# A change to a kernel

A Trainium2 kernel in raw Bass for eight cores. Each change is traced through the code before it is run; then its result is given, and at the end why.

## The inputs

From the reference program:

~~~python
D_MODEL = 1024
BATCH = 1
SEQ = 512
DEPTH = 1
GDN_HEADS = 4
GDN_DK = 64
GDN_DV = 64
GDN_CONV = 4
GDN_CHUNK = 64
MOBA_HEADS = 4
MOBA_HD = 64
MOBA_BLOCK = 256
MOBA_TOPK = 3
MOBA_QCHUNK = 32
MLA_HEADS = 4
MLA_Q_LORA = 192
MLA_KV_LORA = 128
MLA_NOPE = 64
MLA_ROPE = 32
MLA_V = 64
MLA_QBLOCK = 128
ROPE_THETA = 10000.0
S5_GROUP = 16
S5_GROUPS = 16
S5_WIDTH = S5_GROUP * S5_GROUPS
S5_STATE = 64
D_FF = 2816
FFN_CONV = 3
EPS = 1e-6
GDN_W = GDN_HEADS * GDN_DV
MOBA_W = MOBA_HEADS * MOBA_HD
MLA_W = MLA_HEADS * MLA_V
D_MIX = GDN_W + MOBA_W + MLA_W + S5_WIDTH
SPLITS = (GDN_HEADS * GDN_DK, GDN_HEADS * GDN_DK, GDN_W, GDN_W, GDN_HEADS, GDN_HEADS,
          MOBA_W, MOBA_W, MOBA_W,
          MLA_Q_LORA, MLA_KV_LORA, MLA_ROPE,
          S5_WIDTH)
N_IN = sum(SPLITS)
kernel_name = 'hymba_style_hybrid_trunk'
~~~

The reference program's inputs, by name, type and shape, before any split over the cores:

~~~text
x: float32 [1, 512, 1024]
norm1_g: float32 [1, 1024]
w_in: float32 [1, 1024, 2408]
gdn_conv_w: float32 [1, 4, 768]
gdn_a_log: float32 [1, 4]
gdn_dt_bias: float32 [1, 4]
gdn_norm_g: float32 [1, 64]
mla_q_norm_g: float32 [1, 192]
mla_w_uq: float32 [1, 192, 384]
mla_kv_norm_g: float32 [1, 128]
mla_w_ukv: float32 [1, 128, 512]
s5_lam_re: float32 [1, 16, 64]
s5_lam_im: float32 [1, 16, 64]
s5_b_re: float32 [1, 16, 64, 16]
s5_b_im: float32 [1, 16, 64, 16]
s5_c_re: float32 [1, 16, 16, 64]
s5_c_im: float32 [1, 16, 16, 64]
s5_d: float32 [1, 16, 16]
s5_log_dt: float32 [1, 16]
s5_glu_w: float32 [1, 256, 256]
s5_glu_b: float32 [1, 256]
w_out: float32 [1, 1024, 1024]
norm2_g: float32 [1, 1024]
ffn_w_up: float32 [1, 1024, 5632]
ffn_conv_w: float32 [1, 3, 5632]
ffn_w_down: float32 [1, 2816, 1024]
final_norm_g: float32 [1024]
~~~

## The kernel

This version passes the check below. Parts that the changes do not touch are left out, as marked.

~~~python
import math
from contextlib import ExitStack
import numpy as np
import concourse.bass as bass
from concourse import mybir
F32 = mybir.dt.float32
BF16 = mybir.dt.bfloat16
ALU = mybir.AluOpType
ACT = mybir.ActivationFunctionType
AX = mybir.AxisListType
CORES = 8
RING = 3
STRIP = 64
P = 128
L = 512
OWN = L // CORES
HALO = 2
WIN = OWN + HALO
W0 = L - WIN
PAD = WIN
D = 1024
KD = D // P
H = 4
HD = 64
PAIRS = H // 2
CH = 64
NCH = L // CH
QC = 2
QT = QC * CH
CONV = 4
QW = QT + CONV
LEVELS = 6
QLORA, KVLORA, ROPE, MLA_QK = 192, 128, 32, 96
G, GW, NS = 16, 16, 64
ST = G * NS // P
PROBS = 3
BLK = 4
DFF = 2816
JF = DFF // P
UPG = JF // 2
EPS = 1e-6
BIG = 1e30
ROUND = 1.5 * 2.0 ** 23
TWO_PI = (6.28125, 1.9350051879882812e-3, 3.0199159819567529e-7)
A_Q, A_K, A_V, A_Z, A_A, A_B, M_Q, M_K, M_V, C_Q, C_KV, C_KR, S_U = (
    0, 256, 512, 768, 1024, 1028, 1032, 1288, 1544, 1800, 1992, 2120, 2152)
MIX_ORDER = [6, 7, 2, 3, 4, 5, 0, 1]
FILL = ["bt", "lt0", "lt1", "lt2", "lt3", "uA", "uB", "z 0", "mk0", "z 1", "mk1", "su", "cq", "horner 0", "bu 0",
        "css", "zm", "bu 1", "kvss", "cqn 0", "scan 0", "mlaq", "mlak0", "mlak1", "y 0", "gelu 0",
        "mlavA", "mlavB", "glu 0", "glu 1", "score 0", "score 1", "diag 0", "score 2", "diag 1"]
LEAD = 0
PACE = (0.0, 0.114, 0.339, 0.424, 0.552, 0.625, 0.714, 0.803, 1.0)
CONSTS = [("ident", P), ("zeros", HALO), ("istack", CH), ("blockones", P), ("dmask", CH), ("level", LEVELS * CH),
          ("selbc", 2 * P), ("seltok", 16), ("scanmask", L), ("steps", P), ("ropec", L), ("ropes", L), ("bmask", 2),
          ("mask", L)]
CO, _at = {}, 0
for _n, _w in CONSTS:
    CO[_n] = _at
    _at += _w
CONST_COLS = _at
VECS = [("n1", KD), ("n2", KD), ("conv", CONV * 6), ("qn", 2), ("kvn", 1), ("glub", 2), ("sd", 2), ("gn", 1), ("lre", ST),
        ("lim", ST), ("ldt", ST), ("dtb", 1), ("alog", 1), ("sign", 1), ("taps", 3 * 2 * JF), ("b", 2 * ST * GW), ("c", 2 * ST * GW)]
VO, _at = {}, 0
for _n, _w in VECS:
    VO[_n] = _at
    _at += _w
VEC_COLS = _at
UNIT = 4 * D
IN_UNITS = 6
U_TOK, U_LATE = 2, 5
U_OUT0 = IN_UNITS
U_FFN0 = U_OUT0 + 2
DPU = 4
DOWNS = -(-JF // DPU)
FFN_ORDER = [("up", 0), ("up", 1)]
for _n in range(DOWNS):
    FFN_ORDER += [("up", _g) for _g in (2 * _n + 2, 2 * _n + 3) if _g < UPG] + [("down", _n)]
UNITS = U_FFN0 + len(FFN_ORDER)
WARM = 3
WUQ, WUKV, WGLU = 2 * D, 3 * D, 3 * D + 512
def constants(core):
    c = np.zeros((P, CONST_COLS), np.float32)
    def put(name, a):
        c[:a.shape[0], CO[name]:CO[name] + a.shape[1]] = a
    r = np.arange(P)
    j, i = r[:, None] % CH, np.arange(CH)[None, :]
    put("ident", np.eye(P, dtype=np.float32))
    put("istack", (j == i).astype(np.float32))
    put("blockones", (r[:, None] // HD == r[None, :] // HD).astype(np.float32))
    put("dmask", np.where(i >= j, 0.0, -BIG).astype(np.float32))
    for l in range(LEVELS):
        s = 1 << l
        m = (j > i) & (i // (2 * s) == j // (2 * s)) & (i // s != j // s)
        c[:, CO["level"] + CH * l:CO["level"] + CH * (l + 1)] = m
    for p in range(PAIRS):
        for a in range(2):
            h = 2 * p + a
            for base in (0, 32):
                c[base + h, CO["selbc"] + P * p + HD * a:CO["selbc"] + P * p + HD * (a + 1)] = 1.0
            for q in range(4):
                c[32 * q + h, CO["seltok"] + 8 * a + 2 * q + p] = 1.0
    put("scanmask", np.broadcast_to((np.arange(L) % CH != 0).astype(np.float32), (P, L)))
    put("steps", np.broadcast_to(np.arange(P, 0, -1).astype(np.float32), (P, P)))
    start = OWN * (core + 1) - L
    freq = np.float32(10000.0) ** (-np.arange(0, ROPE, 2, dtype=np.float32) / np.float32(ROPE))
    ang = np.maximum(np.arange(start, start + L), 0).astype(np.float32)[None, :] * freq.astype(np.float32)[:, None]
    cos, sin = np.cos(ang).astype(np.float32), np.sin(ang).astype(np.float32)
    put("ropec", np.tile(np.concatenate([cos, cos]), (4, 1)))
    put("ropes", np.tile(np.concatenate([-sin, sin]), (4, 1)))
    put("bmask", (r[:, None] // NS == np.arange(2)[None, :]).astype(np.float32))
    key, query = np.arange(L)[None, :], (W0 + np.arange(WIN))[:, None]
    real = (key + start >= 0) | (query + start < 0)
    put("mask", np.where((key <= query) & real, 0.0, -BIG).astype(np.float32))
    return c
def vectors(a):
    v = np.zeros((P, VEC_COLS), np.float32)
    def put(name, arr, row=0, col=0):
        v[row:row + arr.shape[0], VO[name] + col:VO[name] + col + arr.shape[1]] = arr
# ... lines 119 to 126 left out
    put("gn", np.tile(a["gdn_norm_g"][0][:, None], (2, 1)))
# ... lines 128 to 133 left out
    put("sign", -np.ones((H, 1), np.float32), row=96)
    put("taps", a["ffn_conv_w"][0].reshape(3 * 2 * JF, P).T)
    for r, name in enumerate(("s5_b_re", "s5_b_im")):
        b = a[name][0].reshape(ST, 2, NS, GW).transpose(1, 2, 0, 3).reshape(P, ST * GW)
        put("b", b, col=ST * GW * r)
    for r, name in enumerate(("s5_c_re", "s5_c_im")):
        b = a[name][0].reshape(ST, 2, GW, NS).transpose(1, 3, 0, 2).reshape(P, ST * GW)
        put("c", b, col=ST * GW * r)
    return v
def weight_units(a):
    w_in, u = a["w_in"][0], np.zeros((UNITS, P, UNIT), np.float32)
    def cols(at, n, width=P):
        t = np.zeros((KD, P, width), np.float32)
        t[:, :, :n] = w_in[:, at:at + n].reshape(KD, P, n)
        return t.transpose(1, 0, 2).reshape(P, KD * width)
# ... lines 149 to 155 left out
    both = np.concatenate([w_in[:, M_V:M_V + 256], w_in[:, S_U:S_U + 256]], 1)
    u[U_TOK] = both.reshape(KD, P, 512).transpose(1, 0, 2).reshape(P, UNIT)
    u[3] = np.concatenate(half(M_K) + half(S_U), 1)
    u[4] = np.concatenate(half(A_Z) + half(M_Q), 1)
# ... lines 160 to 169 left out
    for n in range(2):
        u[U_OUT0 + n] = out[4 * n:4 * n + 4].transpose(1, 0, 2).reshape(P, UNIT)
    up = a["ffn_w_up"][0].reshape(KD, P, 2, UPG, 256)
    up = up.transpose(3, 1, 0, 2, 4).reshape(UPG, P, UNIT)
    down = np.zeros((DPU * DOWNS, P, D), np.float32)
    down[:JF] = a["ffn_w_down"][0].reshape(JF, P, D)
    down = down.reshape(-1, DPU, P, D).transpose(0, 2, 1, 3).reshape(-1, P, UNIT)
    for i, (part, n) in enumerate(FFN_ORDER):
        u[U_FFN0 + i] = (up if part == "up" else down)[n]
    return u
_INS = ["x", "norm1_g", "w_in", "gdn_conv_w", "gdn_a_log", "gdn_dt_bias", "gdn_norm_g", "mla_q_norm_g",
# ... lines 181 to 183 left out
def hybrid_core(nc, a):
    ctx = ExitStack()
    with ctx:
        def sb(name, shape, dt=F32):
            return ctx.enter_context(nc.sbuf_tensor(name, shape, dt))
        def sem(name):
            return ctx.enter_context(nc.semaphore(name))
        def sems(name):
            return [sem(f"{name}{p}") for p in range(PAIRS)]
        const = sb("const", [P, CONST_COLS])
        vec = sb("vec", [P, VEC_COLS])
        ring = sb("ring", [P, RING, UNIT])
        hT = sb("hT", [P, KD, PAD + L])
        rstd = sb("rstd", [P, L])
# ... lines 198 to 211 left out
        GDN = 4 * 2 * L + 3 * L + 2 * 2 * QT
# ... lines 213 to 228 left out
        BC = 2 * ST * 2 * GW
# ... lines 230 to 250 left out
        conv = [magz[:].rearrange("p s t -> p (s t)")[:, 4 * OWN * b:4 * OWN * b + 4 * OWN].rearrange("p (m t) -> p m t", m=4)
                for b in range(2)]
        g_all = gkv[:].rearrange("p j t -> p (j t)")[:, 0:JF * OWN].rearrange("p (j t) -> p j t", j=JF)
        rstd_row = gate[:, 0, :]
        def frame(k, first=0, n=L):
            return hT[:, k, PAD + first:PAD + first + n]
        blocks_of, stack_of = [], []
        for p in range(PAIRS):
# ... lines 259 to 265 left out
            BLOCKED = at
# ... lines 267 to 274 left out
            s["vnew"] = gk[p][:, 2 * QT:3 * QT].rearrange("p (c v) -> p c v", c=QC)
            blocks_of.append(b)
            stack_of.append(s)
        k0_raw = stack_of[0]["U"].rearrange("p c i -> p (c i)")
        rA, rB = (mov[0:4].rearrange("p b n -> p (b n)")[:, L * n:L * n + L] for n in range(2))
        gate_arg, gate_log = (mov[0:100].rearrange("p b n -> p (b n)")[64:100, L * n:L * n + L] for n in range(2))
        rC, rD = (utok[0:4].rearrange("p b n -> p (b n)")[:, L * n:L * n + L] for n in range(2))
        squares = s5buf[:, 0:KD * L].rearrange("p (k t) -> p k t", k=KD)
        power = s5buf[:, 0:S5T].rearrange("p (r s t) -> p r s t", r=2, s=ST)
        tmp = s5buf[:, S5T:S5T + 4 * ST * WIN]
        prod = tmp.rearrange("p (m s t) -> p m s t", m=4, s=ST)
        zprod = tmp[:, 0:4 * L].rearrange("p (m s b c) -> p m s b c", m=4, s=ST // 2, b=BLK)
        rotated = s5buf[:, 0:2 * ST * WIN].rearrange("p (r n) -> p r n", r=2)
        apart = s5buf[:, 2 * ST * WIN:3 * ST * WIN].rearrange("p (f m t) -> p f m t", f=2, m=4)
        rot4 = rotated.rearrange("p r (s t) -> p r s t", s=ST)
        late = hT[:].rearrange("p k t -> p (k t)")
        k96 = late[0:MLA_QK, 0:H * L].rearrange("p (h t) -> p h t", h=H)
        mlav = late[:, H * L:H * L + D].rearrange("p (b n) -> p b n", b=BLK)
        prob = [late[0:WIN, H * L + D + L * b:H * L + D + L * b + L] for b in range(PROBS)]
        ropet = utok[:].rearrange("p b n -> p (b n)").rearrange("p (m t) -> p m t", m=2)
        x2T = utok[:].rearrange("p b n -> p (b n)")[:, 0:KD * WIN].rearrange("p (k t) -> p k t", k=KD)
        junk = mov[:].rearrange("p b n -> p (b n)")
        x2_squares = junk[:, 0:KD * WIN].rearrange("p (k t) -> p k t", k=KD)
        gain = rstd
        y_sb = gkv[:].rearrange("p j t -> p (j t)")[:, JF * OWN:JF * OWN + L]
        slots = [[ring[:, r, :]] for r in range(RING)] + [[late[:, 0:UNIT]], [rot[:], s5w[:, 0:2 * D]]]
        slots += [[arena[:, UNIT * n:UNIT * n + UNIT]] for n in range(4)]
        S_FRAME, S_S5, S_GDN, S_S5BUF = RING, RING + 1, RING + 2, RING + 5
        FFN_SLOTS = [S_S5, S_S5BUF, U_LATE % RING, S_GDN, S_GDN + 1, S_GDN + 2, S_FRAME, U_OUT0 % RING,
                     (U_OUT0 + 1) % RING]
        ps = ctx.enter_context(nc.psum_tensor("ps", [P, 8 * L], F32))
        def bank(b, n=L, at=0):
            return ps[:, b * L + at:b * L + at + n]
        both_parts = ps[:, 4 * L:8 * L].rearrange("p (h q c a i) -> p h q c a i", h=2, q=PAIRS, c=NCH // 2, a=2)
        beta_k = utok[:].rearrange("p b n -> p (b n)").rearrange("p (c a i) -> p c a i", c=NCH, a=2)
        YT = ps[0:CH, 2 * L:4 * L].rearrange("p (c n) -> p c n", c=NCH)
        WB = ps[:, 2 * L:4 * L]
        s_x = [sem(f"frame_loaded{k}") for k in range(KD)]
        s_const, s_vec, s_win, s_gain, s_store = (sem(n) for n in (
            "constants_loaded", "vectors_loaded", "window_loaded", "gain_loaded", "stored"))
        slot_loaded = [sem(f"weights_loaded{s}") for s in range(RING + 6)]
        first_loaded = [sem(f"first_tile_loaded{m}") for m in range(3)]
        tile_done = sem("tile_in_psum")
        side_done, side_used = ({n: sem(f"{n}_{what}") for n in ("qss", "tok")} for what in ("in_psum", "used"))
        tile_used = [sem(f"tile_used{b}") for b in range(2)]
        act_step, dve_step, pool_step = sem("scalar_step"), sem("vector_step"), sem("pool_step")
        cleared, identity_set, blocks_clear, pad_clear, masks16 = (sem(n) for n in (
            "constants_set", "identity_set", "blocks_cleared", "pad_cleared", "bf16_masks_ready"))
        s_n1, sq_ready, sq_added, gained, raw_used, rms_ps, rstd_ready, h_ready, k0_conv = (sem(n) for n in (
            "gain1_loaded", "squares", "squares_added", "frame_times_gain", "unnormed_used", "square_sums", "rstd_ready",
            "h_ready", "k0_convolved"))
        conv0, silu_done, row_act, row_dve = (sem(n) for n in (
            "conv_first_tap", "silu_done", "rows_by_scalar", "rows_by_vector"))
        qsq, q_ready = sem("q_squares"), sem("q_normed")
        pre_ps, pre_act, pre_dve, late_ps, late_act, late_dve = (sems(n) for n in (
            "operands_in_psum", "operands_by_scalar", "operands_by_vector", "outputs_in_psum", "outputs_by_scalar",
            "outputs_by_vector"))
        K_NORMED, DECAY_ARG, BETA_K, LT_DONE, KW_KD_DONE, ATT_DONE, BETA_V = range(1, 8)
        K_SUMS, GAMMA, BETA, KK, KQ, V_TOKENS = range(1, 7)
        K_SQUARES, K_FACTOR, G_LAST, G_EXP, K_HALF, K_BLOCKS, DECAY = range(1, 8)
        U_W, W_T, TRANSITIONS, W_STATE, O_PS, O_T = range(1, 7)
        U_DONE, W_DONE, WT_DONE, PT_DONE, O_SQUARES, O_FACTOR = range(1, 7)
        V_NEW, O_SUMS, O_HALF, O_NORMED, MIXED = range(1, 6)
        GATE_LOGS, GAMMAS, LAST_LESS_GAMMA, BETA_DECAY = range(1, 5)
        qd_ready, vbd_ready, m1_ps, m1_ready, x_ready, yt_ps, invT_ready, m2_ps, kv_ps, state_ready = (sems(n) for n in (
            "qd_blocks", "v_blocks", "m1_ps", "m1_ready", "inverse", "inverse_transposed", "inverse_blocks", "m2_ps",
            "state_ps", "state_ready"))
        z_ready = sem("z_silu_ready")
        (s5_act, s5_dve, mag_ready, rot_ready, power_ready, bbd_ready, ct_ready, z_ps, z_used, zred_ready,
         bu_ps, rot_prod, rot_sum, apart_ready, unrot, xs_ready, y_ps, yd_ready, gelu_ready, glu_ps, glu_sig, s5mix,
         magz_ready) = (sem(n) for n in (
            "s5_by_scalar", "s5_by_vector", "decay_powers", "rotations", "powers", "b_blocks", "c_blocks",
            "block_states_ps", "block_states_used", "block_states", "bu_ps", "rotated_products",
            "rotated_sums", "inputs_apart", "unrotated_products", "states_ready", "y_ps", "y_plus_d", "gelu", "glu_ps",
            "glu_gate", "s5_mixed", "scan_decay"))
        (cq_fac, kv_fac, cq_ready, kv_ready, q_copied, krot, kcopy) = (
            sem(n) for n in ("cq_factor", "ckv_factor", "cq_normed", "ckv_normed", "mla_q_copied", "rope_key",
                             "rope_key_copied"))
        sc_ps, sc_max, p_exp, diag_ready, pT_ps, pT_ready, pv_done, attmix = (sem(n) for n in (
            "scores", "scores_max", "prob_exp", "norm_diagonal", "prob_transposed", "probT_ready", "pv_done",
            "attention_mixed"))
        out_done, x2_ready, x2_sq, h2_ready = (sem(n) for n in ("out_product", "x2_ready", "x2_squares", "h2_ready"))
        up_done, up_scaled, up_tap, up_mid, up_conv, up_silu, g_ready, row_ps, row_ready, down_done = (
            sem(n) for n in ("up_in_psum", "up_scaled", "up_first_tap", "up_second_tap", "up_conv_done", "up_silu", "g_ready",
                             "norm_row_ps", "norm_row_ready", "down_done"))
        x3_sq, x3_sum, x3_fac, y_ready = (sem(n) for n in ("x3_squares", "x3_sums", "x3_factor", "out_ready"))
        def C(name, w=None, lo=0, hi=P, off=0):
            return const[lo:hi, CO[name] + off:CO[name] + off + (w or dict(CONSTS)[name])]
        def V(name, col=0, n=1, lo=0, hi=P):
            return vec[lo:hi, VO[name] + col:VO[name] + col + n]
        ident, istack = C("ident"), C("istack")
        S = lambda k: s5p[:, k, :]
        def blocks(t, c):
            return t[:, c].rearrange("p a i -> p (a i)")
        def flat(t):
            return t.rearrange("p c i -> p (c i)")
        def half(t, e):
            return t[HD * e:HD * e + HD]
        def ps3(b, n=NCH, at=0):
            return bank(b, n * CH, at).rearrange("p (c i) -> p c i", c=n)
        PARTS = {n: 8 for n in ("misc", "k0", "v0", "k1", "v1", "ckv", "mk0", "mk1", "mvA", "mvB", "uA", "uB")}
        PARTS.update(q=2, su=2, zm=4, cq=2)
        SUB = {"misc": (0, 0), "k0": (0, 1), "v0": (0, 2), "k1": (0, 3), "v1": (1, 0), "q": (1, 1), "ckv": (1, 3),
               "mk0": (3, 0), "mk1": (3, 1), "su": (3, 2), "zm": (4, 0), "cq": (5, 0)}
        SILU = ["k0", "v0", "q", "k1", "v1"]
        SIDE = {"qss": 2, "tok": 3}
        def done(name):
            return (side_done[name], 1) if name in SIDE else (tile_done, TN[name] + 1)
        def used(name):
            return (side_used[name], 1) if name in SIDE else (tile_used[TN[name] % 2], TN[name] // 2 + 1)
        def tile_bank(name):
            return SIDE[name] if name in SIDE else TN[name] % 2
        slot_of = [u % RING if u < U_FFN0 else FFN_SLOTS[(u - U_FFN0) % len(FFN_SLOTS)] for u in range(UNITS)]
        turn = [slot_of[:u + 1].count(slot_of[u]) for u in range(UNITS)]
        def loaded(u):
            return slot_loaded[slot_of[u]], 16 * len(slots[slot_of[u]]) * turn[u]
        def slot(u):
            return slots[slot_of[u]][0]
        def weights_at(u, at, n):
            pieces = slots[slot_of[u]]
            piece, at = divmod(at, UNIT // len(pieces))
            return pieces[piece][:, at:at + n]
        def tile(name):
            return [("proj", (name, i)) for i in range(PARTS.get(name, 1))] + [("evac", name)]
        def steps(plan):
            out = []
            for name in plan:
                out += [(name.split()[0], int(name.split()[1]))] if " " in name else tile(name)
            return out
        def chain(p):
            levels = [(s, (p, l)) for l in range(1, LEVELS) for s in ("m1", "m2")]
            return ([("gkk", p), ("gkq", p), ("gv", p), ("m1", (p, 0))] + levels + [("yt", p), ("guw", p), ("gpt", p)]
                    + [("rec", (p, c)) for c in range(NCH - 1)] + [("gws", p), ("gfin", p), ("gout", p), ("gfac", p), ("gouT", p)])
        def woven(main, fill):
            out, n = [], 0
            for m, step in enumerate(main):
                out.append(step)
                part, rest = divmod((m + 1) / len(main) * (len(PACE) - 1), 1)
                part = int(part)
                share = PACE[part] + rest * (PACE[min(part + 1, len(PACE) - 1)] - PACE[part])
                upto = round(len(fill) * share)
                out += fill[n:upto]
                n = upto
            return out
        def side_by_side(first, second):
            out = []
            for m in range(max(len(first), len(second))):
                out += first[m:m + 1] + second[m:m + 1]
            return out
        ORDER = [("rms", 0)] + tile("misc")[:8] + [("s5coef", 0), ("rmssum", 0), ("evac", "misc"), ("norm", 0), ("rows", 0)]
        ORDER += tile("k0") + [("rows", 1)] + tile("v0") + [("rows", 2), ("s5tab", 0)] + tile("q")
        ORDER += [("rows", 3), ("silu", "k0"), ("silu", "v0"), ("silu", "q"), ("identity", 0)] + tile("k1") + tile("tok")
        ORDER += [("s5bar", 0)] + tile("v1")[:4] + [("gnorm", 0)] + tile("v1")[4:6] + tile("qss")[:1] + tile("v1")[6:]
# ... lines 428 to 448 left out
        OUTS = [arg for step, arg in ORDER if step == "out"]
        TILES = [arg for step, arg in ORDER if step == "evac" and arg not in SIDE]
        TN = {n: i for i, n in enumerate(TILES)}
        UNIT_FREE = {0: [done("k1")], 1: [done("ckv")], 2: [done("uB")], 3: [done("su")], 4: [done("zm")],
                     5: [done("mlavB"), (glu_ps, 2)]}
        for n in range(2):
            UNIT_FREE[U_OUT0 + n] = [(out_done, max(i + 1 + (i == KD - 1) for i, k in enumerate(OUTS) if k // 4 == n))]
        for i, (part, n) in enumerate(FFN_ORDER):
            UNIT_FREE[U_FFN0 + i] = [(up_done if part == "up" else down_done, n + 1)]
        def slot_free(u):
            if turn[u] > 1:
                return UNIT_FREE[max(v for v in range(u) if slot_of[v] == slot_of[u])]
            first = {S_FRAME: [(pv_done, 2 * H)], S_S5: [(y_ps, 1)], S_S5BUF: [(y_ps, 1)]}
            first.update({S_GDN + n: [(late_dve[p], MIXED) for p in range(PAIRS)] for n in range(3)})
            return first.get(slot_of[u], [])
        def head_of(u):
            return u // H, u % H
        SCALE = (HD ** -0.5, MLA_QK ** -0.5)
        wide_free = {}
        last = None
        count = [0, 0]
        for step, arg in ORDER:
            key = (step, arg)
            if step == "m1" and arg[1] or step == "yt":
                p = arg if step == "yt" else arg[0]
                wide_free[key] = last
                count[p] += 2
                last = (invT_ready[p], count[p])
            elif step == "guw":
                wide_free[key] = last
                last = (late_act[arg], W_DONE)
            elif step == "gpt":
                wide_free[key] = last
                last = (late_act[arg], PT_DONE)
        block = ctx.enter_context(nc.Block())
        @block.sync
        def _(sp):
            sp.dma_start(n1[:], a["vectors"][:, 0:KD]).then_inc(s_n1, 16)
            for k in range(KD):
                sp.dma_start(frame(k), a["frame"][k]).then_inc(s_x[k], 16)
                if k == 0:
                    sp.dma_start(slot(0)[:, 0:D], a["weights"][0][:, 0:D]).then_inc(first_loaded[0], 16)
            sp.dma_start(vec[:], a["vectors"]).then_inc(s_vec, 16)
            for m in range(1, 3):
                sp.dma_start(slot(0)[:, D * m:D * m + D], a["weights"][0][:, D * m:D * m + D]).then_inc(first_loaded[m], 16)
            sp.dma_start(const[:], a["constants"]).then_inc(s_const, 16)
            sp.dma_start(slot(0)[:, 3 * D:], a["weights"][0][:, 3 * D:]).then_inc(loaded(0)[0], 16)
            for u in range(1, UNITS):
                for s, n in slot_free(u):
                    sp.wait_ge(s, n)
                if u == U_FFN0:
                    sp.wait_ge(krot, 1)
                    sp.dma_start(x2T.rearrange("p k t -> p (k t)"), a["window"]).then_inc(s_win, 16)
                pieces = slots[slot_of[u]]
                n = UNIT // len(pieces)
                for i, piece in enumerate(pieces):
                    m = n if u < UNITS - 1 else min(n, D * (JF - DPU * (DOWNS - 1)) - n * i)
                    if m > 0:
                        sp.dma_start(piece[:, 0:m], a["weights"][u][:, n * i:n * i + m]).then_inc(loaded(u)[0], 16)
                if u == U_FFN0 + len(FFN_SLOTS):
                    sp.wait_ge(kv_ready, 1)
                    for hf in range(2):
                        sp.dma_start(gain[OWN * hf:OWN * hf + OWN, :],
                                     a["gain"][:, L * hf:L * hf + L].broadcast_to([OWN, L])).then_inc(s_gain, 16)
            sp.wait_ge(y_ready, 1)
            for hf in range(2):
                sp.dma_start(a["out"][:, L * hf:L * hf + L], y_sb[OWN * hf:OWN * hf + OWN, :]).then_inc(s_store, 16)
            sp.wait_ge(s_store, 32)
        @block.tensor
        def _(pe):
            def mm(out, lhsT, rhs, start=True, stop=True):
                return pe.matmul(out, lhsT, rhs, start=start, stop=stop)
            def strips(out, lhsT, rhs, start=True, stop=True):
                for at in range(0, lhsT.shape[-1], STRIP):
                    ins = mm(out[at:at + STRIP], lhsT[:, at:at + STRIP], rhs, start, stop)
                return ins
            def weights_of(name):
                if name in ("misc", "k0", "v0"):
                    pe.wait_ge(first_loaded[SUB[name][1]], 16)
                elif name in SUB:
                    pe.wait_ge(*loaded(SUB[name][0]))
                elif name in ("mvA", "mvB", "uA", "uB"):
                    pe.wait_ge(*loaded(U_TOK))
            def project(name, i):
                b, ins = tile_bank(name), None
                if i == 0:
                    weights_of(name)
                    if name not in SIDE and TN[name] >= 2:
                        pe.wait_ge(*used(TILES[TN[name] - 2]))
                if name in ("misc", "k0", "v0", "k1", "v1", "ckv", "mk0", "mk1"):
                    u, sub = SUB[name]
                    if name == "misc":
                        pe.wait_ge(gained, i + 1)
                    if name == "v0":
                        pe.wait_ge(h_ready, i + 1)
                    ins = mm(bank(b), slot(u)[:, D * sub + P * i:D * sub + P * i + P], frame(i), i == 0, i == KD - 1)
                    if name == "k0" and i < KD - 1:
                        ins.then_inc(raw_used, 1)
                elif name in ("mvA", "mvB", "uA", "uB"):
# ... lines 548 to 551 left out
                    for k in (k0, k0 + 1):
                        ins = mm(bank(b, 256, 256 * (m % 2)), frame(k, first, P),
                                 slot(U_TOK)[:, 512 * k + col:512 * k + col + 256], k == 0, k == KD - 1)
                elif name in ("q", "su", "zm", "cq"):
                    u, sub = SUB[name]
                    n, m_rows = (QW, P) if name == "q" else (WIN, QLORA - P if name == "cq" and i else P)
                    for k in range(KD):
                        w = slot(u)[:, D * (sub + i) + P * k:D * (sub + i) + P * k + m_rows]
                        ins = strips(bank(b, n, n * i)[0:m_rows], w, frame(k, L - n, n), k == 0, k == KD - 1)
                elif name == "qss":
# ... lines 562 to 588 left out
                elif name == "mlaq":
                    pe.wait_ge(cq_ready, 2)
                    for m in range(4):
                        w = slot(U_LATE)[:, WUQ + P * m:WUQ + P * m + P]
                        w1 = slot(U_LATE)[0:64, WUQ + 512 + P * m:WUQ + 512 + P * m + P]
                        strips(bank(b, WIN, WIN * m), w, cq[:, 0], True, False)
                        ins = strips(bank(b, WIN, WIN * m), w1, cq[0:64, 1], False, True)
                elif name in ("mlak0", "mlak1"):
                    pe.wait_ge(kv_ready, 1)
                    m = WUKV + P * int(name[-1])
                    ins = mm(bank(b), slot(U_LATE)[:, m:m + P], ckv[:])
                else:
                    for m in range(2):
                        t = 2 * (name == "mlavB") + m
                        ins = mm(bank(b, 256, 256 * m), ckv[:, P * t:P * t + P],
                                 slot(U_LATE)[:, WUKV + 256:WUKV + 512])
                if i == PARTS.get(name, 1) - 1:
                    ins.then_inc(done(name)[0], 1)
            def inverse_transposed(p, l, key):
                s = stack_of[p]
                pe.wait_ge(x_ready[p], l + 1)
                if wide_free[key]:
                    pe.wait_ge(*wide_free[key])
                for c in range(NCH):
                    ins = pe.transpose(YT[:, c, :], s["X"][:, c], ident)
                ins.then_inc(yt_ps[p], 1)
            def col(p, c, w=CH, at=0):
                return bank(4 + p, w, at + w * c)
            mixed = {6: (s5mix, 1), 7: (s5mix, 2), 0: (late_dve[0], MIXED), 1: (late_dve[1], MIXED)}
            mixed.update({2 + pr: (attmix, pr + 1) for pr in range(4)})
            for step, arg in ORDER:
# ... lines 620 to 777 left out
                elif step == "glu" and arg == 0:
                    pe.wait_ge(gelu_ready, 2)
                    pe.wait_ge(*loaded(U_LATE))
                    for f in range(2):
                        w = slot(U_LATE)[:, WGLU + P * f:WGLU + P * f + P]
                        w1 = slot(U_LATE)[:, WGLU + 256 + P * f:WGLU + 256 + P * f + P]
                        strips(bank(7, WIN, WIN * f), w, su[:, 0], True, False)
                        strips(bank(7, WIN, WIN * f), w1, su[:, 1], False, True).then_inc(glu_ps, 1)
                elif step == "out":
# ... lines 787 to 789 left out
                    pe.wait_ge(*mixed[k])
                    pe.wait_ge(*loaded(U_OUT0 + arg // 4))
                    for m in range(KD):
                        w = slot(U_OUT0 + arg // 4)[:, D * (arg % 4) + P * m:D * (arg % 4) + P * m + P]
                        ins = strips(bank(2 + m // 4, WIN, WIN * (m % 4)), w, mix[:, k],
                                     arg == OUTS[0] and m % 4 == 0, arg == OUTS[-1] and m % 4 == 3)
# ... lines 796 to 814 left out
                    if m == 0:
                        r = slice(HD * (h % 2), HD * (h % 2) + HD)
                        q_, k_ = moq[r, h // 2], mok[r, h // 2]
                    else:
                        q_, k_ = q96[:, h], k96[:, h]
                    mm(bank(6 + u % 2)[0:WIN], q_, k_, True, False)
                    mm(bank(6 + u % 2)[0:WIN], ident16[:], mask16[:], False, True).then_inc(sc_ps, 1)
                elif step == "pt":
                    u = arg
                    pe.wait_ge(diag_ready, u + 1)
                    if u == 0:
                        pe.wait_ge(*used(TILES[-2]))
                        pe.wait_ge(*used(TILES[-1]))
                    else:
                        pe.wait_ge(pT_ready, u)
                    for k in range(BLK):
                        ins = strips(bank(0, WIN, WIN * k), prob[u % PROBS][:, P * k:P * k + P], diag[:, u % PROBS])
                    ins.then_inc(pT_ps, 1)
                elif step == "pv":
                    u = arg
                    m, h = head_of(u)
                    e, pr = h % 2, u // 2
                    pe.wait_ge(pT_ready, u + 1)
                    if u == 0:
                        pe.wait_ge(*used("mvB"))
                    if u == H:
                        pe.wait_ge(*used("mlavB"))
                    if pr and e == 0:
                        pe.wait_ge(attmix, pr)
                    v_ = mov if m == 0 else mlav
                    out = bank(1, WIN)[HD * e:HD * e + HD]
                    for k in range(BLK):
                        ins = mm(out, v_[:, k, HD * h:HD * h + HD], probT[:, u % 2, k], k == 0, k == BLK - 1)
                    ins.then_inc(pv_done, 1)
            pe.wait_ge(h2_ready, 2)
            def up_group(g, u):
                pe.wait_ge(*loaded(u))
                if g == 1:
                    pe.wait_ge(x2_sq, 1)
                    for k in range(KD):
                        ins = mm(bank(6, WIN), ones[:], x2_squares[:, k], k == 0, k == KD - 1)
                    ins.then_inc(row_ps, 1)
                if g >= 2:
                    pe.wait_ge(up_scaled, g - 1)
                for m in range(4):
                    for k in range(KD):
                        ins = strips(bank(4 + g % 2, WIN, WIN * m), weights_at(u, L * k + P * m, P), h2T[:, k],
                                     k == 0, k == KD - 1)
                ins.then_inc(up_done, 1)
            def halves(lhsT, rhs, start, stop):
                for hf in range(2):
                    ins = mm(bank(0)[OWN * hf:OWN * hf + OWN], lhsT, rhs[hf], start, stop)
                return ins
            def down_part(n, u):
                pe.wait_ge(*loaded(u))
                if n == 0:
                    for k in range(4):
                        for hf in range(2):
                            mm(bank(0, P, P * k)[OWN * hf:OWN * hf + OWN], x2T[:, 4 * hf + k, HALO:WIN], ident, k == 0, False)
                for j in range(DPU * n, min(DPU * n + DPU, JF)):
                    if j % 2 == 0:
                        pe.wait_ge(g_ready, j // 2 + 1)
                    ins = halves(g_all[:, j], [weights_at(u, D * (j % DPU) + L * hf, L) for hf in range(2)], False,
                                 j == JF - 1)
                ins.then_inc(down_done, 1)
            for i, (part, n) in enumerate(FFN_ORDER):
                (up_group if part == "up" else down_part)(n, U_FFN0 + i)
            pe.wait_ge(x3_sq, 1)
            for hf in range(2):
                ins = mm(bank(1, 1)[OWN * hf:OWN * hf + OWN], istack, stat[:, 2:3])
            ins.then_inc(x3_sum, 1)
        @block.scalar
        def _(act):
            chain_n = [0]
            def link(ins):
                chain_n[0] += 1
                ins.then_inc(act_step, 1)
                act.wait_ge(act_step, chain_n[0])
            def use_ln_exp():
                act.preload_act_table_set("natural_log_exp_and_others")
            use_ln_exp()
            act.wait_ge(cleared, 5)
            def inverse_blocks(p):
                for e in range(2):
                    act.activation(half(blocks_of[p]["Y"], e)[:, :, e, :], YT[:, :, CH * e:CH * e + CH],
                                   ACT.Copy).then_inc(invT_ready[p], 1)
            conv_n, mask_done = 0, False
            for step, arg in ORDER:
                if step == "s5coef":
                    act.wait_ge(s_vec, 16)
                    act.activation(S(2), V("ldt", n=ST), ACT.Exp).then_inc(s5_act, 1)
                    act.wait_ge(s5_dve, 1)
                    act.activation(S(9), S(3), ACT.Exp).then_inc(s5_act, 1)
# ... lines 908 to 1128 left out
            def tile_of(g, m):
                return m // 2 * JF + 2 * g + m % 2
            for g in range(UPG):
                act.wait_ge(up_scaled, g + 1)
                if g >= 2:
                    act.wait_ge(g_ready, g - 1)
                for m in range(4):
                    act.activation(conv[g % 2][:, m], up_sb[g % 2][:, m, HALO:WIN], ACT.Copy,
                                   scale=V("taps", 2 * 2 * JF + tile_of(g, m))).then_inc(up_tap, 1)
                act.wait_ge(up_conv, 4 * g + 2)
                act.activation(conv[g % 2][:, 0:2], conv[g % 2][:, 0:2], ACT.Silu).then_inc(up_silu, 1)
            use_ln_exp()
            act.wait_ge(down_done, DOWNS)
            act.activation(junk[:, 0:L], bank(0), ACT.Square, accum_out=stat[:, 2:3]).then_inc(x3_sq, 1)
            act.wait_ge(x3_sum, 1)
# ... lines 1144 to 1146 left out
        def _(dve):
            chain_n = [0]
            def link(ins):
                chain_n[0] += 1
                ins.then_inc(dve_step, 1)
                dve.wait_ge(dve_step, chain_n[0])
            def taps(dst, b, at, col, name):
                for tap, back in ((2, 1), (1, 2), (0, 3)):
                    n = dst.shape[1]
                    skip = max(0, back - at)
                    src = k0_raw[:, 0:n - skip] if name == "k0" else bank(b, n - skip, at + skip - back)
                    ins = dve.scalar_tensor_tensor(dst[:, skip:], src,
                                                   V("conv", 6 * tap + col), dst[:, skip:], ALU.mult, ALU.add)
                    if back < 3:
                        link(ins)
                return ins
            def tokc(q, p, e=None):
                v = tok[:] if e is None else tok[64 * e:64 * e + 64]
                return v[:, :, q, p:p + 1].broadcast_to([P if e is None else 64, NCH, CH])
            conv_n = 0
            for step, arg in ORDER:
                if step == "s5coef":
                    dve.wait_ge(s_vec, 16)
                    dve.tensor_scalar(S(0), V("lre", n=ST), -1e-4, None, ALU.min)
                    link(dve.tensor_copy(S(1), V("lim", n=ST)))
                    dve.wait_ge(s5_act, 1)
# ... lines 1173 to 1177 left out
                    for part in TWO_PI:
                        link(dve.scalar_tensor_tensor(S(6), S(5), -part, src, ALU.mult, ALU.add))
                        src = S(6)
                    link(dve.tensor_scalar(S(6), S(6), math.pi, -math.pi, ALU.min, ALU.max))
                    link(dve.scalar_tensor_tensor(S(16), S(6), -1.0, S(6), ALU.mult, ALU.max))
                    dve.tensor_scalar(S(16), S(16), -1.0, math.pi / 2, ALU.mult, ALU.add).then_inc(s5_dve, 1)
# ... lines 1184 to 1289 left out
                elif step == "gates":
# ... lines 1291 to 1298 left out
                    dve.scalar_tensor_tensor(s["DT"], s["DT"], 0.0, C("dmask").unsqueeze(1).broadcast_to([P, NCH, CH]),
                                             ALU.min, ALU.add).then_inc(pre_dve[p], 1)
                    dve.wait_ge(pre_dve[p], K_NORMED)
                    dve.wait_ge(pre_ps[p], BETA)
# ... lines 1303 to 1383 left out
                elif step == "z":
# ... lines 1385 to 1387 left out
                    mine = slice(ST // 2 * arg, ST // 2 * arg + ST // 2)
                    for m, (zi, bi) in enumerate(((0, 0), (1, 1), (0, 1), (1, 0))):
                        z = bank(6 + zi).rearrange("p (s b c) -> p s b c", s=ST // 2, b=BLK)
                        coef = bbd[:, bi, mine].rearrange("p s g c -> p s (g c)").unsqueeze(2).broadcast_to(
# ... lines 1392 to 1398 left out
                elif step == "bu":
# ... lines 1400 to 1403 left out
                    bu = [bank(6 + r, ST // 2 * WIN).rearrange("p (s t) -> p s t", t=WIN) for r in range(2)]
                    for m, (r, t) in enumerate(((0, rotc), (1, rots), (0, rots), (1, rotc))):
                        ins = dve.tensor_tensor(prod[:, m, mine], bu[r], t[:, mine, 0:WIN], ALU.mult)
                    ins.then_inc(rot_prod, 1)
                elif step == "scan":
# ... lines 1409 to 1413 left out
                    link(ins)
                    for m, (r, t) in enumerate(((0, rotc), (1, rots), (0, rots), (1, rotc))):
                        ins = dve.tensor_tensor(prod[:, m], rot4[:, r], t[:, :, 0:WIN], ALU.mult)
                    ins.then_inc(unrot, 1)
# ... lines 1418 to 1459 left out
            for g in range(UPG):
# ... lines 1461 to 1464 left out
                for tap, tap_sem, out_sem in ((1, up_tap, up_mid), (0, up_mid, up_conv)):
                    for m in range(4):
                        dve.wait_ge(tap_sem, 4 * g + (4 if tap else m + 1))
                        t = conv[g % 2][:, m]
                        dve.scalar_tensor_tensor(t, up_sb[g % 2][:, m, tap:tap + OWN],
                                                 V("taps", 2 * JF * tap + m // 2 * JF + 2 * g + m % 2), t, ALU.mult,
                                                 ALU.add).then_inc(out_sem, 1)
                dve.wait_ge(up_conv, 4 * g + 4)
# ... lines 1473 to 1481 left out
            def link(ins):
                chain_n[0] += 1
                ins.then_inc(pool_step, 1)
                pool.wait_ge(pool_step, chain_n[0])
            def copy(out, src):
                return pool.tensor_scalar(out, src, 1.0, 0.0, ALU.mult, ALU.add)
# ... lines 1488 to 1595 left out
def kernel(**inputs):
# ... lines 1597 to 1600 left out
    nc = _bacc.Bacc("TRN2", target_bir_lowering=False, num_devices=1)
    shared = {"weights": weight_units(a), "vectors": vectors(a), "gain": _np.ascontiguousarray(a["final_norm_g"][None, :])}
    x = _np.concatenate([_np.zeros((L - OWN, D), _np.float32), a["x"][0]])
    maps = []
    for core in range(CORES):
        frame = x[OWN * core:OWN * core + L]
        maps.append(dict(shared, frame=_np.ascontiguousarray(frame.T.reshape(KD, P, L)),
                         window=_np.ascontiguousarray(frame[W0:].T.reshape(KD, P, WIN).transpose(1, 0, 2).reshape(P, KD * WIN)),
                         constants=constants(core)))
    aps = {n: nc.dram_tensor(n, arr.shape, F32, kind="ExternalInput").ap() for n, arr in maps[0].items()}
    aps["out"] = nc.dram_tensor("out", (OWN, D), F32, kind="ExternalOutput").ap()
# ... lines 1612 to 1615 left out
~~~

## The check

Each version is built for the chip and then run in the instruction-level simulator with its race detector on. The run must end, and the outputs must be finite and agree with the reference within bounds. A version can fail by a data race, a semaphore race, a deadlock, NaN or inf, wrong values, a read of memory that it has not written, or a refusal by the build. The simulator fills memory that was never written with NaN and refuses most reads of bytes that still belong to an earlier tile.

## Change 1, to the kernel above

~~~diff
--- before.py
+++ after.py
@@ -77,6 +77,8 @@
     FFN_ORDER += [("up", _g) for _g in (2 * _n + 2, 2 * _n + 3) if _g < UPG] + [("down", _n)]
 UNITS = U_FFN0 + len(FFN_ORDER)
 WARM = 3
+PART = D
+AHEAD = 2
 WUQ, WUKV, WGLU = 2 * D, 3 * D, 3 * D + 512
 def constants(core):
     c = np.zeros((P, CONST_COLS), np.float32)
@@ -313,6 +315,7 @@
         s_const, s_vec, s_win, s_gain, s_store = (sem(n) for n in (
             "constants_loaded", "vectors_loaded", "window_loaded", "gain_loaded", "stored"))
         slot_loaded = [sem(f"weights_loaded{s}") for s in range(RING + 6)]
+        slot_odd = [sem(f"odd_parts_loaded{s}") for s in range(RING + 6)]
         first_loaded = [sem(f"first_tile_loaded{m}") for m in range(3)]
         tile_done = sem("tile_in_psum")
         side_done, side_used = ({n: sem(f"{n}_{what}") for n in ("qss", "tok")} for what in ("in_psum", "used"))
@@ -386,8 +389,11 @@
             return SIDE[name] if name in SIDE else TN[name] % 2
         slot_of = [u % RING if u < U_FFN0 else FFN_SLOTS[(u - U_FFN0) % len(FFN_SLOTS)] for u in range(UNITS)]
         turn = [slot_of[:u + 1].count(slot_of[u]) for u in range(UNITS)]
+        transfers = [(1, 0) if u < U_FFN0 else (2, 2) if u < UNITS - 1 else (1, 1) for u in range(UNITS)]
         def loaded(u):
-            return slot_loaded[slot_of[u]], 16 * len(slots[slot_of[u]]) * turn[u]
+            return slot_loaded[slot_of[u]], 16 * sum(transfers[v][0] for v in range(u + 1) if slot_of[v] == slot_of[u])
+        def odd_loaded(u):
+            return slot_odd[slot_of[u]], 16 * sum(transfers[v][1] for v in range(u + 1) if slot_of[v] == slot_of[u])
         def slot(u):
             return slots[slot_of[u]][0]
         def weights_at(u, at, n):
@@ -493,18 +499,23 @@
                 sp.dma_start(slot(0)[:, D * m:D * m + D], a["weights"][0][:, D * m:D * m + D]).then_inc(first_loaded[m], 16)
             sp.dma_start(const[:], a["constants"]).then_inc(s_const, 16)
             sp.dma_start(slot(0)[:, 3 * D:], a["weights"][0][:, 3 * D:]).then_inc(loaded(0)[0], 16)
+            sent = []
             for u in range(1, UNITS):
                 for s, n in slot_free(u):
                     sp.wait_ge(s, n)
                 if u == U_FFN0:
                     sp.wait_ge(krot, 1)
                     sp.dma_start(x2T.rearrange("p k t -> p (k t)"), a["window"]).then_inc(s_win, 16)
-                pieces = slots[slot_of[u]]
-                n = UNIT // len(pieces)
-                for i, piece in enumerate(pieces):
-                    m = n if u < UNITS - 1 else min(n, D * (JF - DPU * (DOWNS - 1)) - n * i)
-                    if m > 0:
-                        sp.dma_start(piece[:, 0:m], a["weights"][u][:, n * i:n * i + m]).then_inc(loaded(u)[0], 16)
+                if u < U_FFN0:
+                    sp.dma_start(slot(u), a["weights"][u]).then_inc(loaded(u)[0], 16)
+                    continue
+                parts = sum(transfers[u])
+                for n in range(parts):
+                    landed, whole = odd_loaded(u) if n % 2 else loaded(u)
+                    if len(sent) >= AHEAD:
+                        sp.wait_ge(*sent[-AHEAD])
+                    sp.dma_start(weights_at(u, PART * n, PART), a["weights"][u][:, PART * n:PART * n + PART]).then_inc(landed, 16)
+                    sent.append((landed, whole - 16 * ((parts - 1 - n) // 2)))
                 if u == U_FFN0 + len(FFN_SLOTS):
                     sp.wait_ge(kv_ready, 1)
                     for hf in range(2):
@@ -849,6 +860,7 @@
             pe.wait_ge(h2_ready, 2)
             def up_group(g, u):
                 pe.wait_ge(*loaded(u))
+                pe.wait_ge(*odd_loaded(u))
                 if g == 1:
                     pe.wait_ge(x2_sq, 1)
                     for k in range(KD):
@@ -867,6 +879,7 @@
                 return ins
             def down_part(n, u):
                 pe.wait_ge(*loaded(u))
+                pe.wait_ge(*odd_loaded(u))
                 if n == 0:
                     for k in range(4):
                         for hf in range(2):
~~~

### Trace

1. The hunks in diff order.
 - Module level: `PART = D` (1024 columns) and `AHEAD = 2`.
 - Semaphores: `slot_odd`, `RING + 6` = 9 more.
 - Counts: `transfers[u]` is a pair (even parts, odd parts). `loaded(u)` sums the even entries, and the new `odd_loaded(u)` sums the odd ones.
 - Sync queue: units 1 to 7 go as one transfer. FFN units go in parts of 1024 columns, alternating two semaphores, with a wait on the part sent two before.
 - TensorE: `up_group` and `down_part` each gain `pe.wait_ge(*odd_loaded(u))`.

2. Unit and slot table. JF = 22, UPG = 11 and DOWNS = 6. `FFN_ORDER` has 11 + 6 = 17 entries, so with U_FFN0 = 8 the total is UNITS = 25. The nine FFN slots are 4, 8, 2, 5, 6, 7, 3, 0, 1 for units 8 to 16. Units 17 to 24 reuse 4, 8, 2, 5, 6, 7, 3, 0. `transfers` is (1,0) for 0 to 7, (2,2) for 8 to 23, and (1,1) for 24. The last entry of `FFN_ORDER` is ("down", 5), which holds rows j = 20 and 21, i.e. 2·D columns. The old code sent min(n, D·(22−20)) = 2048 columns of it. Two parts of 1024 are the same bytes, so the short unit is covered exactly.

3. Do the early counts still agree? Unit 0 increments `loaded(0)[0]` once, by the `3 * D:` transfer, giving 16; (1,0) gives 16. Slot 0 holds units 0, 3 and 6, so `loaded(6)` = 48, as 16·1·3 gave before. Slot 1 (1, 4, 7) reaches 48, and slot 2 (2, 5) reaches 32. Every ring slot has one piece, so `sp.dma_start(slot(u), a["weights"][u])` moves [128, 4096] to [128, 4096], the old transfer. The `continue` skips only the gain test for u = 17, which is never reached with u below 8.

4. The first FFN unit by hand. u = 8 is slot 4, with two pieces of 2048 (`rot` and `s5w`). `loaded(8)` = 32, `odd_loaded(8)` = 32, parts = 4.
 - n = 0: even; recorded target 32 − 16·(3//2) = 16. No wait.
 - n = 1: odd; 32 − 16·(2//2) = 16. `len(sent)` is 1, no wait.
 - n = 2: waits even ≥ 16; recorded 32 − 16·(1//2) = 32.
 - n = 3: waits odd ≥ 16; recorded 32.
 `weights_at(8, 1024·n, 1024)` gives divmod by 2048: pieces 0, 0, 1, 1 at offsets 0, 1024, 0, 1024. No part crosses a piece. The source slice `PART * n` matches the concatenated order that `weights_at` reads later. u = 9 then waits even slot 4 ≥ 32 before its first part.

5. Middle trips. u = 10 is slot 2, already at 32 from units 2 and 5. `loaded(10)` = 16·(1+1+2) = 64; the parts record 48 and 64, odd 16 and 32. u = 16 is slot 1: 48 + 32 = 80, with parts 64 and 80. u = 17 is slot 4 again: even 64, odd 64; parts record 48, 48, 64, 64. Its first part waits on `sent[-2]`, which is unit 16's n = 2, even slot 1 ≥ 80. That value is reached by transfers already issued.

6. Last trip. u = 24 is slot 0: even 16·(3 + 2 + 1) = 96, odd 16·(2 + 1) = 48. parts = 2: n = 0 records 96 − 16·(1//2) = 96, and n = 1 records 48 − 0 = 48. Actual increments: units 0, 3, 6 give 48, u = 15 gives 32 and 32, and u = 24 gives 16 and 16. These agree.

7. Can a partial wait be met by the wrong increments? The Trainium skill's DMA page warns that two transfers in flight on one semaphore can satisfy a wait with a mixture of engine completions. Part n = 2 uses the same semaphore as n = 0. It is issued only after `sp.wait_ge(*sent[-AHEAD])` has seen n = 0's full count. The same holds for 1 and 3. Hence each semaphore carries one FFN part in flight within a unit. At most two parts are in flight in all, and they sit on different semaphores.

8. Does that hold over reuse? For u = 15, slot 0 should be exactly 48 when its part 0 leaves. `slot_free(15)` waits on `out_done` for unit 6, and the `out` step waited `loaded(U_OUT0 + ...)` first, so 48 has landed. For u = 10, `UNIT_FREE[5]` waits `mlavB` and `(glu_ps, 2)`, behind the `loaded(U_LATE)` wait at `glu`. For u = 17, `(up_done, 1)` follows TensorE's waits for even 32 and odd 32 of u = 8. No TensorE wait can therefore be overtaken by the next turn's increments.

9. Can a reader start early? The readers of FFN slots are `weights_at(u, ...)` in `up_group` and in `down_part`. Both wait the even and the odd total of unit u before their first matmul on it. In `down_part(0)` the identity matmuls that add x2T come after both waits as well. For u = 24, j = 20 reads part 0 (even) and j = 21 reads part 1 (odd). Both are covered.

10. Can a part overwrite live bytes? `slot_free(u)` is still waited at the loop head, before any part of u. The first use of slot 4 waits `(y_ps, 1)`, of slot 3 `(pv_done, 8)`, and of slots 5 to 7 the two MIXED counts. Those lines are unchanged, and every part comes behind them on the same queue. The parts of one unit are disjoint.

11. Could the extra Sync waits close a cycle? Each new wait names a transfer already issued, and a transfer waits for no engine afterwards. The window load still precedes unit 8, and the gain load still follows unit 17. Sync is only delayed by finite transfers. The two last parts are never waited on by Sync, but TensorE waits for both before `down_done` 6, and `y_ready` lies behind that.

12. Build matters. Counting the printed names gives about 145 semaphores, so about 154 with nine more, against the 256 on the core, of which some are reserved. No SBUF or PSUM is added. `PART` does not clash with the local `PARTS`. `odd_loaded` is called only for u ≥ 8, so no wait of 0 arises. Left-out lines in project and kernel cannot be checked, but `loaded` keeps its values for units below 8.

13. Weighing. No fault was found. The riskiest new access is the second even part landing on the semaphore of the first. It is closed by `sp.wait_ge(*sent[-AHEAD])`, whose targets were checked for turns one and two and for the short last unit. The expectation is that this version runs to the end with the same values.

Verdict before the run: it passes the check (chance of passing: 94 in 100).

### Result

The version passed the check. It also gave the right result on a Trainium2 chip.

## Why change 1 passed

A near version failed with a semaphore race:

~~~text
SemaphoreRace: SP (I-85) waits for semaphore $117 weights_loaded4 >= 16, which can be met by SP (I-82) (incremented it to 16) and also by SP (I-83) (incremented it to 32): on hardware the wait may pass after either.
~~~

From that version to this one:

~~~diff
--- before.py
+++ after.py
@@ -316,4 +316,5 @@
             "constants_loaded", "vectors_loaded", "window_loaded", "gain_loaded", "stored"))
         slot_loaded = [sem(f"weights_loaded{s}") for s in range(RING + 6)]
+        slot_odd = [sem(f"odd_parts_loaded{s}") for s in range(RING + 6)]
         first_loaded = [sem(f"first_tile_loaded{m}") for m in range(3)]
         tile_done = sem("tile_in_psum")
@@ -389,7 +390,9 @@
         slot_of = [u % RING if u < U_FFN0 else FFN_SLOTS[(u - U_FFN0) % len(FFN_SLOTS)] for u in range(UNITS)]
         turn = [slot_of[:u + 1].count(slot_of[u]) for u in range(UNITS)]
-        transfers = [1 if u < U_FFN0 else UNIT // PART if u < UNITS - 1 else JF - DPU * (DOWNS - 1) for u in range(UNITS)]
+        transfers = [(1, 0) if u < U_FFN0 else (2, 2) if u < UNITS - 1 else (1, 1) for u in range(UNITS)]
         def loaded(u):
-            return slot_loaded[slot_of[u]], 16 * sum(transfers[v] for v in range(u + 1) if slot_of[v] == slot_of[u])
+            return slot_loaded[slot_of[u]], 16 * sum(transfers[v][0] for v in range(u + 1) if slot_of[v] == slot_of[u])
+        def odd_loaded(u):
+            return slot_odd[slot_of[u]], 16 * sum(transfers[v][1] for v in range(u + 1) if slot_of[v] == slot_of[u])
         def slot(u):
             return slots[slot_of[u]][0]
@@ -507,10 +510,11 @@
                     sp.dma_start(slot(u), a["weights"][u]).then_inc(loaded(u)[0], 16)
                     continue
-                landed, whole = loaded(u)
-                for n in range(transfers[u]):
+                parts = sum(transfers[u])
+                for n in range(parts):
+                    landed, whole = odd_loaded(u) if n % 2 else loaded(u)
                     if len(sent) >= AHEAD:
                         sp.wait_ge(*sent[-AHEAD])
                     sp.dma_start(weights_at(u, PART * n, PART), a["weights"][u][:, PART * n:PART * n + PART]).then_inc(landed, 16)
-                    sent.append((landed, whole - 16 * (transfers[u] - 1 - n)))
+                    sent.append((landed, whole - 16 * ((parts - 1 - n) // 2)))
                 if u == U_FFN0 + len(FFN_SLOTS):
                     sp.wait_ge(kv_ready, 1)
@@ -857,4 +861,5 @@
             def up_group(g, u):
                 pe.wait_ge(*loaded(u))
+                pe.wait_ge(*odd_loaded(u))
                 if g == 1:
                     pe.wait_ge(x2_sq, 1)
@@ -875,4 +880,5 @@
             def down_part(n, u):
                 pe.wait_ge(*loaded(u))
+                pe.wait_ge(*odd_loaded(u))
                 if n == 0:
                     for k in range(4):
~~~

The place most likely to break is the pacing wait on the Sync queue, `sp.wait_ge(*sent[-AHEAD])`. It asks for a partial count while the next part is already in flight. With parts alternating between `slot_loaded` and `slot_odd`, the part in flight during that wait increments the other semaphore.

For unit 8 (slot 4), part 2 is issued only after the even semaphore holds 16, and part 3 only after the odd one does. Each target therefore has one possible source, and `whole - 16 * ((parts - 1 - n) // 2)` gives 16, 16, 32, 32.

The near version put all four parts on `weights_loaded4`. Before part 2 it waited for `>= 16` with parts 0 and 1 both outstanding. The message names that case: the wait I-85 can be met by I-82 or by I-83. The line that removes it is `landed, whole = odd_loaded(u) if n % 2 else loaded(u)`.

The rule is stated in the message and agrees with the Trainium skill's DMA page: two transfers in flight on one semaphore can fill each other's count, since each of up to 16 engines adds its own increment.

When a slot is reused, the counts in `slot_free(u)` follow TensorE's waits on the earlier unit's totals (both totals for an FFN unit, the even one alone for units 5 to 7), so no old increment is pending.

The trace in hindsight. The forecast was right. Step 7 decided it: part n = 2 shares a semaphore with n = 0 and leaves only after n = 0's full count; the near version's message shows the failure this prevents. Step 8 carried the argument across slot reuse, and steps 4 to 6 have the right counts. Step 8 takes the wait ahead of the `out` matmuls from printed lines. Step 12's total of "about 145 semaphores" is an estimate, since left-out lines could declare more; the successful build settles that the nine extra ones fit. The chip run gave the right result.

To carry over. When a weight load is split into parts with a wait on an earlier part, check that every increment of the awaited semaphore that the wait does not count is ordered after the wait or after the increments it counts, within a unit and when the slot is reused.
